# A change to a kernel

A Trainium2 kernel in Tile. Each change is traced through the code before it is run; then its result is given, and at the end why.

## The inputs

From the reference program:

~~~python
D_MODEL = 1024
BATCH = 1
SEQ = 256
DEPTH = 2
N_HEADS = 16
HEAD_DIM = D_MODEL // N_HEADS
N_KV_GROUPS = 4
HEADS_PER_GROUP = N_HEADS // N_KV_GROUPS
N_BRANCH = 3
CMP_LEN = 32
CMP_STRIDE = 16
CMP_HIDDEN = 4 * HEAD_DIM
SLC_LEN = 64
SLC_TOP_N = 16
WINDOW = 512
Q_BLOCK = 64
D_FF = 2816
CONV_WIDTH = 3
RMS_EPS = 1e-6
NEG_INF = -1e30
FORCE_SCORE = 1e30
kernel_name = "yoco_shortconv_nsa_macaron_trunk"
_drawn_inputs = setup_inputs
def setup_inputs(seed: int = 0) -> dict:
    key = jax.random.key(seed)
    ks = jax.random.split(key, 20)
    f32 = jnp.float32
    D = D_MODEL
    n_a = DEPTH // 2
    n_b = DEPTH - n_a
    kv_cols = N_BRANCH * 2 * N_KV_GROUPS * HEAD_DIM
    def dense(k, shape, fan_in):
        return jax.random.normal(k, shape, f32) * fan_in ** -0.5
    def small(k, shape, s):
        return jax.random.normal(k, shape, f32) * s
    return {
        "x": jax.random.normal(ks[0], (BATCH, SEQ, D), f32),
        "c": jax.random.normal(ks[1], (BATCH, D), f32),
        "ada_w": dense(ks[2], (DEPTH, D, 9 * D), D),
        "ada_b": small(ks[3], (DEPTH, 9 * D), 0.01),
        "norm_g": 1.0 + small(ks[4], (DEPTH, 3, 2, D), 0.05),
        "ffn_w_in": dense(ks[5], (DEPTH, 2, D, 2 * D_FF), D),
        "ffn_w_out": dense(ks[6], (DEPTH, 2, D_FF, D), D_FF),
        "a_w_in": dense(ks[7], (n_a, D, 3 * D), D),
        "a_conv": dense(ks[8], (n_a, CONV_WIDTH, D), CONV_WIDTH),
        "a_w_out": dense(ks[9], (n_a, D, D), D),
        "kv_norm_g": 1.0 + small(ks[10], (D,), 0.05),
        "kv_ada_w": dense(ks[11], (D, 2 * D), D),
        "kv_ada_b": small(ks[12], (2 * D,), 0.01),
        "kv_w": dense(ks[13], (D, kv_cols), D),
        "cmp_pos": small(ks[14], (2, CMP_LEN, HEAD_DIM), 0.1),
        "cmp_w1": dense(ks[15], (2, CMP_LEN * HEAD_DIM, CMP_HIDDEN), CMP_LEN * HEAD_DIM),
        "cmp_w2": dense(ks[16], (2, CMP_HIDDEN, HEAD_DIM), CMP_HIDDEN),
        "b_w_in": dense(ks[17], (n_b, D, N_HEADS * HEAD_DIM + N_BRANCH * N_HEADS), D),
        "b_w_out": dense(ks[18], (n_b, N_HEADS * HEAD_DIM, D), N_HEADS * HEAD_DIM),
    }
def setup_inputs(seed=0):
    import zlib
    import numpy as np
    out = dict(_drawn_inputs(seed))
    spreads = {}
    factors = {'ada_b': 2.838, 'kv_norm_g': 3.079, 'kv_ada_b': 8.0, 'cmp_pos': 9.158}
    for name, (base, spread) in spreads.items():
        noise = np.random.default_rng([zlib.crc32(name.encode()), seed]).standard_normal(out[name].shape)
        drawn = base * np.exp(spread * noise) if base else spread * noise
        out[name] = jnp.asarray(drawn.astype(out[name].dtype))
    for name, factor in factors.items():
        out[name] = (out[name] * factor).astype(out[name].dtype)
    return out
~~~

## The kernel

This version passes the check below. Parts that the changes do not touch are left out, as marked.

~~~python
from contextlib import ExitStack
import numpy as np
import concourse.bass as bass
import concourse.tile as tile
from concourse import mybir
from concourse._compat import with_exitstack
F32 = mybir.dt.float32
F32R = mybir.dt.float32r
AF = mybir.ActivationFunctionType
OP = mybir.AluOpType
AX = mybir.AxisListType
D = 1024
S = 256
KC = 8
FC = 22
NH = 16
EPS = 1e-6
ADA = [(1, 0, 2), (4, 3, 5), (7, 6, 8), (19, 18, None), (10, 9, 11), (13, 12, 14), (16, 15, 17)]
class Trunk:
    RAW = 3
    UNITS = 6
    GEM = 3
    G_FFN = (1.5, 1.5, 1.5, 0.45)
    G_CONV = 0.75
    G_KV = 1.25
    G_ATT = 1.5
    def __init__(self, ctx, tc, aps):
        self.tc, self.nc, self.a = tc, tc.nc, aps
        self.const = ctx.enter_context(tc.tile_pool(name="const", bufs=1))
        self.wp = ctx.enter_context(tc.tile_pool(name="wp", bufs=1))
        self.tmp = ctx.enter_context(tc.tile_pool(name="tmp", bufs=2))
        self.ps = ctx.enter_context(tc.tile_pool(name="ps", bufs=1, space=bass.MemoryType.PSUM))
        self.gp = ctx.enter_context(tc.tile_pool(name="gp", bufs=1))
        self.big = ctx.enter_context(ExitStack())
        ctx.enter_context(tc.manual_schedule())
    def quarter(self):
        return self.wp.tile([128, 1024], F32, name="quarter", bufs=5)
    def swap(self, name):
        self.big.close()
        self.pool = self.big.enter_context(self.tc.tile_pool(name=name, bufs=1))
        return self.pool
    def w_init(self):
        a = self.a
        p = self.plan = []
        def half(name, src, h, pool="A"):
            p.append((src, [(*name, 2 * h + i) for i in range(2)], pool, 1024))
        def wi(n, b, h, pool="A"):
            half(("wi", n, b), a["wi"][n, b, h], h, pool)
        def wo(n, b):
            p.append((a["wo"][n, b], [("wo", n, b, i) for i in range(2)], "B", 1024))
        def ffn(n, late, pools="AAAB"):
            if not late:
                for i in range(4):
                    wi(n, i // 2, i % 2, pools[i])
                wo(n, 0)
                wi(n, 2, 0)
                wi(n, 2, 1)
            for b in range(2, 10):
                wi(n, b + 1, 0)
                if late and b == 2:
                    wo(n, 0)
                wo(n, b - 1)
                wi(n, b + 1, 1)
            wo(n, 9)
            wo(n, 10)
        def cv(j, h, pool="A"):
            half(("cv", j), a["cv"][j, h], h, pool)
        wi(0, 2, 0), wi(0, 2, 1)
        ffn(0, True)
        for j in range(6):
            cv(j, 0)
# ... lines 72 to 75 left out
        half(("ao",), a["ao"][3], 3)
        ffn(1, False, "ABAA")
        for h in range(2):
            half(("vv",), a["vv"][h], h)
        for h in range(2):
            half(("kk",), a["kk"][h], h, "AB"[h])
        for i in range(2):
            half(("kw", i), a["kw"][i], 0, "B")
        ffn(2, False, "AABA")
        for h in range(2):
            half(("q0",), a["q0"][h], h)
        p.append((a["bg"], [("bg", 0)], "A", 384))
        p.extend((a["w1"][i], [], None, 2048) for i in range(4))
        for i in range(2):
            half(("q1", i), a["q1"][i], 0)
        for i in range(4):
            half(("bo",), a["bo"][i], i, "AAAB"[i])
        ffn(3, False, "BAAA")
        self.units = [(i, u) for i, q in enumerate(p) for u in range(len(q[1]))]
        self.whole = [i for i, q in enumerate(p) if not q[1]]
        self.raw, self.spl = {}, {}
        self.n_dma = self.n_spl = 0
    def w_dma(self, upto):
        while self.n_dma < min(upto, len(self.plan)):
            src, keys, _, n = self.plan[self.n_dma]
            t = self.wp.tile([128, 2048], F32, name="raw", bufs=self.RAW)
            w = n * max(len(keys), 1)
            self.nc.sync.dma_start(t[:, :w], src)
            self.raw[self.n_dma] = t
            self.n_dma += 1
    def fwd(self, n, g=0.0):
        nc = self.nc
        todo = []
        for i, u in self.units[self.n_spl:self.n_spl + n]:
            keys, pool, w = self.plan[i][1:]
            self.w_dma(i + 1)
            raw = self.raw[i][:, u * w:u * w + w]
            pl, bufs, tag = (self.wp, self.UNITS, "A") if pool == "A" else (self.pool, 4, "B")
            hi = pl.tile([128, 1024], F32R, name="whi" + tag, bufs=bufs)
            lo = pl.tile([128, 1024], F32R, name="wlo" + tag, bufs=bufs)
            nc.scalar.activation(hi[:, :w], raw, AF.Copy)
            self.spl[keys[u]] = (hi, lo)
            todo.append((i, u == len(keys) - 1, hi[:, :w], lo[:, :w], raw))
            self.n_spl += 1
        for i, last, hi, lo, raw in todo:
            self.pump(g / len(todo))
            nc.vector.tensor_sub(lo, raw, hi.bitcast(F32))
            if last:
                self.raw.pop(i)
                self.w_dma(i + 1 + self.RAW)
        if not todo:
            self.pump(g)
    def w_whole(self):
        i = self.whole.pop(0)
        self.w_dma(i + 1)
        def free():
            self.raw.pop(i)
            self.w_dma(i + 1 + self.RAW)
        return self.raw[i], free
    def unit(self, *key):
        while key not in self.spl:
            self.fwd(1)
        return self.spl[key]
    def g_init(self):
        o = []
        for sc, sh, gt in ADA:
            o += [(m, k) for k in range(KC) for m in (sc, sh)]
            if gt is not None:
                o += [(gt, k) for k in range(KC)]
        self.g_order = o
        self.g_raw = {}
        self.n_gd = self.n_g = 0
        self.credit = 0.0
        self.g_count = dict.fromkeys(range(20), 0)
        self.g_done = set()
    def g_dma(self, upto):
        while self.n_gd < min(upto, len(self.g_order)):
            i = self.n_gd % 11
            if self.n_gd < 16 and i < 8:
                t = self.pool.tile([128, D], F32R, name="whiB" if i < 4 else "wloB", bufs=4).bitcast(F32)
            else:
                t = self.gp.tile([128, D], F32, name="graw", bufs=self.GEM)
            self.nc.sync.dma_start(t, self.a["ada"][self.n_gd])
            self.g_raw[self.n_gd] = t
            self.n_gd += 1
# ... lines 161 to 166 left out
        self.nc.vector.scalar_tensor_tensor(w, w, 1.0, self.sc, op0=OP.mult, op1=OP.mult,
                                            accum_out=self.mod[:, m, k:k + 1])
# ... lines 169 to 190 left out
    def g_need(self, m):
        while m not in self.g_done:
            self.g_step()
    def pump(self, rate):
        self.credit += rate
        while self.credit >= 1:
            self.g_step()
            self.credit -= 1
    def bank(self, name="in"):
        return self.ps.tile([128, 512], F32, name=name, bufs=2)
    def mm3(self, out, xh, xl, wh, wl, start, stop):
        mm = self.nc.tensor.matmul
        mm(out, xh, wh, start=start, stop=False, skip_group_check=True)
        mm(out, xh, wl, start=False, stop=False, skip_group_check=True)
        mm(out, xl, wh, start=False, stop=stop, skip_group_check=True)
    def prod(self, name, t, o=None, us=range(4)):
        o = o or self.bank()
        ts = slice(t * 128, t * 128 + 128)
        for u in us:
            wh, wl = self.unit(*name, u)
            for k in (2 * u, 2 * u + 1):
                sl = slice(k % 2 * 512, k % 2 * 512 + 512)
                self.mm3(o, self.hx[:, k, 0, ts], self.hx[:, k, 1, ts], wh[:, sl], wl[:, sl], k == 0, k == KC - 1)
            if t:
                self.spl.pop((*name, u))
        return o
    def prod_out(self, t, rows, first, last, each=None):
        ts = slice(t * 128, t * 128 + 128)
        if first:
            self.y[t] = [self.ps.tile([128, 512], F32, name="y", bufs=4) for _ in range(2)]
        un = [self.unit(*key) for _, key in rows]
        for c in range(2):
            sl = slice(c * 512, c * 512 + 512)
            for i, (h, _) in enumerate(rows):
                self.mm3(self.y[t][c], h[:, 0, ts], h[:, 1, ts], un[i][0][:, sl], un[i][1][:, sl],
                         first and i == 0, last and i == len(rows) - 1)
            if each:
                each(c)
        if t:
            for _, key in rows:
                self.spl.pop(key)
    def turned(self, src, n):
        o = self.bank("tr")
        for i in range(n):
            self.nc.tensor.transpose(o[:, i * 128:i * 128 + 128], src[:, i * 128:i * 128 + 128], self.ident)
        return o[:, :n * 128].rearrange("p (n t) -> p n t", n=n)
    def hilo(self, h, src):
        self.nc.scalar.activation(h[0], src, AF.Copy)
        self.nc.vector.tensor_sub(h[1], src, h[0].bitcast(F32))
    def row_of(self, m):
        self.g_need(m)
        for c in range(2):
            o = self.bank("tr")
            for i in range(4):
                self.nc.tensor.transpose(o[:, i * 128:i * 128 + 128],
                                         self.mod[:, m, 4 * c + i:4 * c + i + 1].to_broadcast([128, 128]), self.ident)
            self.nc.scalar.activation(self.G[:, c * 512:c * 512 + 512], o, AF.Copy)
    def squares(self, src, name, c):
        nc = self.nc
        if c == 0:
            self.st = {**getattr(self, "st", {}), name: self.tmp.tile([128, 4], F32, name="st" + name)}
        s = self.st[name]
        nc.scalar.activation(self.tmp.tile([128, 512], F32, name="junk", bufs=1), src, AF.Square, scale=1.0 / 32,
                             accum_out=s[:, c:c + 1])
        add = lambda o, x, y, op=OP.add: nc.gpsimd.tensor_tensor(o, x, y, op=op)
        if c == 0:
            add(s[:, 2:3], s[:, 0:1], self.eps)
# ... lines 258 to 261 left out
    def mean_y(self, t, c):
        self.r[t] = self.squares(self.y[t][c], "y%d" % t, c)
    def gated(self, t, c):
        sl = slice(c * 512, c * 512 + 512)
        self.nc.vector.tensor_mul(self.Z[:, t, sl], self.y[t][c], self.G[:, sl])
    def post_x(self, t, c):
        sl = slice(c * 512, c * 512 + 512)
        x = self.X[:, t, sl]
        self.nc.vector.scalar_tensor_tensor(x, self.Z[:, t, sl], self.r[t], x, op0=OP.mult, op1=OP.add)
    def mean_x(self, t, c):
        self.r2[t] = self.squares(self.X[:, t, c * 512:c * 512 + 512], "x%d" % t, c)
    def normed(self, t, c):
        sl = slice(c * 512, c * 512 + 512)
        self.nc.vector.tensor_scalar(self.Z[:, t, sl], self.X[:, t, sl], self.r2[t], None, op0=OP.mult)
    def h_turned(self, t):
        return [self.turned(self.Z[:, t, c * 512:c * 512 + 512], 4) for c in range(2)]
    def h_split(self, t, p, ma, mb, between={}):
        nc = self.nc
        ts = slice(t * 128, t * 128 + 128)
        a, b = self.mod[:, ma, :], self.mod[:, mb, :]
        hi, lo = self.hx[:, :, 0, ts], self.hx[:, :, 1, ts]
        h = [self.tmp.tile([128, 4, 128], F32, name="h32") for _ in range(2)]
        for k in range(4):
            nc.scalar.activation(h[0][:, k, :], p[0][:, k, :], AF.Identity, bias=b[:, k:k + 1], scale=a[:, k:k + 1])
            nc.scalar.activation(hi[:, k, :], h[0][:, k, :], AF.Copy)
            if k == 0:
                nc.vector.tensor_mul(h[1], p[1], a[:, 4:8, None].to_broadcast([128, 4, 128]))
            nc.vector.tensor_sub(lo[:, k, :], h[0][:, k, :], hi[:, k, :].bitcast(F32))
            if k == 0:
                nc.vector.tensor_add(h[1], h[1], b[:, 4:8, None].to_broadcast([128, 4, 128]))
            if k in between:
                between[k]()
        nc.scalar.activation(hi[:, 4:8, :], h[1], AF.Copy)
        nc.vector.tensor_sub(lo[:, 4:8, :], h[1], hi[:, 4:8, :].bitcast(F32))
    def turn_over(self, rows, ma, mb, first, mid=None, more=(1, 2)):
        self.g_need(ma)
        self.g_need(mb)
        def each0(c):
            if c == 0 and mid:
                mid()
            self.mean_y(0, c)
            self.gated(0, c)
        def each1(c):
            if c == 0:
                for i in range(2):
                    self.post_x(0, i)
                    self.mean_x(0, i)
                self.gated(1, 0)
                self.mean_y(1, 0)
        self.prod_out(0, rows, False, True, each0)
        self.prod_out(1, rows, False, True, each1)
        self.normed(0, 0)
        self.normed(0, 1)
        self.mean_y(1, 1)
        self.gated(1, 1)
        P = lambda f, *a: lambda: f(*a)
        self.h_split(0, self.h_turned(0), ma, mb, {1: P(self.post_x, 1, 0), 2: P(self.post_x, 1, 1)})
        for i in range(2):
            self.mean_x(1, i)
        first[0]()
        self.fwd(more[0])
        self.normed(1, 0)
        self.normed(1, 1)
        self.fwd(more[1])
        first[1]()
        p = self.h_turned(1)
        first[2]()
        self.h_split(1, p, ma, mb)
        first[3]()
    def ffn_pool(self):
        self.swap("fp")
    def H_tile(self):
        return self.pool.tile([128, 2, 2, S], F32R, name="H", bufs=4)
    def evac_in(self, o):
        nc = self.nc
        sg = self.tmp.tile([128, 256], F32, name="sg")
        ht = self.tmp.tile([128, 256], F32, name="ht", bufs=4)
        nc.scalar.activation(sg, o[:, 0:256], AF.Silu)
        nc.vector.tensor_mul(ht, o[:, 256:512], sg)
        return ht
    def turn_in(self, ht, H, t):
        ts = slice(t * 128, t * 128 + 128)
        o = self.turned(ht, 2)
        return lambda: self.hilo((H[:, :, 0, ts], H[:, :, 1, ts]), o)
    def rows(self, n, b):
        return [(self.Hs[b][:, i], ("wo", n, b, i)) for i in range(2)]
    def pair(self, name, evac):
        o = {}
        def p0():
            o[0] = self.prod((*name, 0), 0)
        def p1():
            evac(0, 0, o.pop(0))
            o[1] = self.prod((*name, 1), 0, None, range(1))
        def p2():
            self.prod((*name, 1), 0, o[1], range(1, 4))
        def p3():
            evac(1, 0, o.pop(1))
        return p0, p1, p2, p3
    def ffn_first(self, n):
        self.ht = {}
        return self.pair(("wi", n), lambda b, t, o: self.ht.__setitem__((b, t), self.evac_in(o)))
    def ffn_head(self, n):
        ht = self.ht
        H = self.Hs = {b: self.H_tile() for b in range(2)}
        o = self.prod(("wi", n, 0), 1)
        self.fwd(2)
        for b in range(2):
            self.turn_in(ht[b, 0], H[b], 0)()
        ht[0, 1] = self.evac_in(o)
        o = self.prod(("wi", n, 1), 1)
        self.fwd(2)
        self.turn_in(ht[0, 1], H[0], 1)()
        ht[1, 1] = self.evac_in(o)
        self.y = [None, None]
        self.prod_out(0, self.rows(n, 0), True, False)
        self.fwd(2)
        self.turn_in(ht[1, 1], H[1], 1)()
        self.prod_out(1, self.rows(n, 0), True, False)
    def ffn(self, n, mg, nxt, first=None):
        g = self.G_FFN[n]
        Hs = self.Hs
        wait = [1]
        if first is not None:
            wait = [0, 1]
            self.y = [None, None]
        new = first is not None
        for b in range(2, 11):
            last = b == 10
            o = self.prod(("wi", n, b), 0) if first is None else first
            first = None
            self.fwd(3 if last else 2, g)
            h0 = self.evac_in(o)
            o = self.prod(("wi", n, b), 1)
            self.fwd(3 if last else 2 * len(wait), g)
            h1 = self.evac_in(o)
            H = Hs[b] = self.H_tile()
            self.turn_in(h0, H, 0)()
            if last:
                self.fwd(3)
                return nxt(self.rows(n, 9) + self.rows(n, 10), lambda: self.turn_in(h1, H, 1)())
            for i, q in enumerate(wait):
                self.prod_out(0, self.rows(n, q), new and i == 0, False)
            e = self.turn_in(h1, H, 1)
            self.fwd(1, g / 2)
            e()
            self.fwd(1, g / 2)
            for i, q in enumerate(wait):
                self.prod_out(1, self.rows(n, q), new and i == 0, False)
                Hs.pop(q)
            new = False
            wait = [b]
            if b == 7:
                self.row_of(mg)
    def conv_first(self):
        nc = self.nc
        y1 = self.Z.rearrange("p t c -> p (t c)").rearrange("p (k t) -> p k t", k=KC)
        V = {}
        Hs = self.Hs = {}
        zero = self.tmp.tile([128, 16], F32, name="zero", bufs=1)[:, 0:2]
        nc.vector.memset(zero, 0.0)
        then = self.then = {}
        def evac(j, t, o):
            ts = slice(t * 128, t * 128 + 128)
            q, p = divmod(j, 3)
            if p < 2:
                cs = self.tmp.tile([128, 256], F32, name="sg")
                vt = self.tmp.tile([128, 256], F32, name="ht", bufs=4)
                nc.scalar.activation(cs, o[:, 0:256], AF.Copy)
                nc.vector.tensor_mul(vt, o[:, 256:512], cs)
                def f():
                    tr = self.turned(vt, 2)
                    if t == 0:
                        V[j] = self.quarter()[:, :2 * (2 + S)].rearrange("p (i t) -> p i t", i=2)
                        nc.vector.tensor_copy(V[j][:, :, 0:2], zero[:, None, :].to_broadcast([128, 2, 2]))
                    v = V[j]
                    nc.scalar.activation(v[:, :, 2 + t * 128:130 + t * 128], tr, AF.Copy)
                    if t:
                        for i in range(2):
# ... lines 440 to 446 left out
            else:
                bm = self.quarter()
                bs, m = bm[:, :512], bm[:, 512:].rearrange("p (i t) -> p i t", i=4)
                nc.scalar.activation(bs, o, AF.Copy)
                def f():
                    tr = self.turned(bs, 4)
                    nc.vector.tensor_mul(m, tr, y1[:, 4 * q:4 * q + 4, ts])
                    for i in range(2):
                        if t == 0:
                            Hs[2 * q + i] = self.H_tile()
                        H = Hs[2 * q + i]
                        self.hilo((H[:, :, 0, ts], H[:, :, 1, ts]), m[:, 2 * i:2 * i + 2, :])
# ... lines 459 to 461 left out
    def conv(self, nxt):
        g = self.G_CONV
        Hs, evac, then = self.Hs, self.evac, self.then
        self.y = [None, None]
        o = self.prod(("cv", 0), 1)
        self.fwd(2, g)
        then[0, 0]()
        then[1, 0]()
        evac(0, 1, o)
        o = self.prod(("cv", 1), 1)
        self.fwd(2, g)
        then[0, 1]()
        evac(1, 1, o)
        for j in range(2, 6):
            o = self.prod(("cv", j), 0)
            self.fwd(3 if j in (2, 3) else 2, g)
            then[j - 1, 1]()
            evac(j, 0, o)
            o = self.prod(("cv", j), 1)
            self.fwd(3 if j in (2, 3) else 2, g)
            then[j, 0]()
            evac(j, 1, o)
            if j == 4:
                self.row_of(5)
        rows = lambda a, b: [(Hs[k // 2][:, k % 2], ("ao", k)) for k in range(a, b)]
        self.prod_out(0, rows(0, 4), True, False)
        self.fwd(2, g)
        then[5, 1]()
        self.prod_out(1, rows(0, 4), True, False)
        self.fwd(2)
        return nxt(rows(4, 8), None)
    def proj(self, name):
        o = self.bank().rearrange("p (c t) -> p c t", c=2)
        mm = self.nc.tensor.matmul
        for u in range(2):
            wh, wl = self.unit(*name, u)
            for k in range(4 * u, 4 * u + 4):
                for c in range(2):
                    sl = slice((k % 4 * 2 + c) * 128, (k % 4 * 2 + c) * 128 + 128)
                    hh, hl = self.hx[:, k, 0, :], self.hx[:, k, 1, :]
                    self.mm3(o[:, c, :], wh[:, sl], wl[:, sl], hh, hl, k == 0 and c == 0, k == KC - 1)
            self.spl.pop((*name, u))
        return o
    def kv_evac(self, b, t, o):
        nc = self.nc
        if b == 0:
            nc.scalar.activation(self.VN[:, t], o.rearrange("p (b k) -> p b k", b=2), AF.Copy)
            return
        ks = self.tmp.tile([128, 4, 128], F32, name="h32")
        nc.scalar.activation(ks.rearrange("p n t -> p (n t)"), o, AF.Copy)
        def f():
            tr = self.turned(ks.rearrange("p n t -> p (n t)"), 4)
            nc.scalar.activation(self.KT[:, :, :, t * 128:t * 128 + 128], tr.rearrange("p (b a) t -> p b a t", b=2),
                                 AF.Copy)
        self.then[t] = f
    def kv_first(self):
        v = lambda t, **k: t.rearrange("p (a b c) -> p a b c", **k)
        self.KT = v(self.quarter(), a=2, b=2)
        self.VN = v(self.quarter(), a=2, b=2)
        self.BD = self.quarter().rearrange("p (a b) -> p a b", a=8)
        self.KC = self.const.tile([128, 2, 32], F32, name="KC")
        self.then = {}
        o = {}
        def p0():
            o[0] = self.prod(("vv",), 0)
        def p1():
            self.kv_evac(0, 0, o[0])
            o[1] = self.prod(("kk",), 0, None, range(1))
        def p2():
            self.prod(("kk",), 0, o[1], range(1, 4))
        def p3():
            self.kv_evac(1, 0, o[1])
        return p0, p1, p2, p3
    def kv_block(self, e):
        nc = self.nc
        b = self.proj(("kw", e))
        self.fwd(2)
        T2 = self.H_tile().rearrange("p a b t -> p (a b) t").bitcast(F32)
        kc = self.BD[:, 4 * e:4 * e + 4].rearrange("p (a b) n -> p a (b n)", a=2)
# ... lines 541 to 546 left out
        return T2
    def kv_side(self, first):
        g = self.G_KV
        T2 = [self.kv_block(0)]
        self.then[0]()
        self.pump(g)
        o = self.prod(("vv",), 1)
        self.fwd(2)
        self.kv_evac(0, 1, o)
        self.pump(g)
        T2.append(self.kv_block(1))
        self.g_need(10)
        self.g_need(9)
        p = self.h_turned(0)
        o = self.prod(("kk",), 1)
        self.h_split(0, p, 10, 9)
        self.fwd(2)
        self.kv_evac(1, 1, o)
        first[0]()
        self.fwd(2)
        self.then[1]()
        p = self.h_turned(1)
        first[1]()
        self.h_split(1, p, 10, 9)
        first[2]()
        first[3]()
        self.bT = [self.blocks_of(e, T2[e]) for e in range(2)]
    def blocks_of(self, e, T2):
        bT = self.quarter()[:, :960].rearrange("p (j g n) -> p j g n", j=16, g=4)
        for g in range(4):
            src = T2[:, g, :]
            ov = bass.AP(tensor=src.tensor, offset=src.offset, ap=[list(src.ap[0]), [2, 16], [16, 15]])
            self.nc.vector.tensor_add(bT[:, :, g, :], ov, self.pos[:, e, :, None].to_broadcast([128, 16, 15]))
        return bT
    def compress(self, e):
# ... lines 582 to 591 left out
        def then():
            hd = self.pool.tile([128, S], F32, name="hd", bufs=2)
            nc.scalar.activation(hd[:60], o[:60], AF.Gelu_apprx_tanh)
            self.hid[e] = hd
        return then
    def cmp_hidden(self):
        nc = self.nc
        self.hT = []
        for e in range(2):
            o = self.bank("tr")[:, :120].rearrange("p (i n) -> p i n", i=2)
            for i in range(2):
                nc.tensor.transpose(o[:, i, :], self.hid[e][:60, i * 128:i * 128 + 128], self.ident[:60, :60])
            t = self.pool.tile([128, 2, 60], F32, name="hT", bufs=2)
            nc.vector.tensor_copy(t, o)
            self.hT.append(t)
    def cmp_keys(self):
# ... lines 608 to 617 left out
        for a in range(2):
            rep = self.pool.tile([128, 2, 4, 32], F32, name="rep", bufs=2)
# ... lines 620 to 625 left out
    def cmp_values(self):
        nc = self.nc
        vp = self.bank("tr")[:, :128].rearrange("p (a d) -> p a d", a=2)
        for a in range(2):
            for i in range(2):
                nc.tensor.matmul(vp[:, a, :], self.rep[a][:, i].rearrange("p c n -> p (c n)"), self.w2[:, i, 128:192],
                                 start=a == 0 and i == 0, stop=a == 1 and i == 1, skip_group_check=True)
        for a in range(2):
            nc.vector.tensor_mul(self.BD[:, 4 * a:4 * a + 4].rearrange("p c (h d) -> p (c h) d", h=2),
                                 vp[:, a, None, :].to_broadcast([128, 8, 64]),
                                 self.rmask[:, :, None].to_broadcast([128, 8, 64]))
    def att_pool(self):
        nc = self.nc
        ap = self.swap("ap")
        self.cst = cs = ap.tile([128, self.a["cst"].shape[1]], F32, name="cst")
        nc.sync.dma_start(cs, self.a["cst"])
        self.w2 = ap.tile([128, 2, 192], F32, name="w2")
# ... lines 643 to 647 left out
        self.Q = ap.tile([128, KC, S], F32, name="q")
        self.G3 = ap.tile([128, 2, 3, 16], F32, name="G3")
        self.hid = {}
    def q_evac(self, t, o):
        qs = self.pool.tile([128, 512], F32, name="qs", bufs=2)
        self.nc.scalar.activation(qs, o, AF.Copy, scale=-0.125)
        def then():
            tr = self.turned(qs, 4)
            self.nc.scalar.activation(self.Q[:, 0:4, t * 128:t * 128 + 128], tr, AF.Copy)
        return then
    def q_first(self):
        o = {}
        def p0():
            o[0] = self.prod(("q0",), 0)
        def p1():
            self.att_pool()
            o[1] = self.q_evac(0, o[0])
            o[2] = self.compress(0)
            self.pump(2)
        def p2():
            o[3] = self.compress(1)
        def p3():
            o[2]()
            o[3]()
            self.pump(3)
            self.then = o[1]
        return p0, p1, p2, p3
    def q_half(self, i, u):
        if u == 0:
            self.qo = self.bank().rearrange("p (c t) -> p c t", c=2)
        wh, wl = self.unit("q1", i - 2, u)
        for k in range(4 * u, 4 * u + 4):
            for c in range(2):
                sl = slice((k % 4 * 2 + c) * 128, (k % 4 * 2 + c) * 128 + 128)
                self.mm3(self.qo[:, c, :], wh[:, sl], wl[:, sl], self.hx[:, k, 0, :], self.hx[:, k, 1, :],
                         k == 0 and c == 0, k == KC - 1)
        self.spl.pop(("q1", i - 2, u))
        if u:
            self.nc.scalar.activation(self.Q[:, 2 * i:2 * i + 2, :], self.qo, AF.Copy, scale=-0.125)
    def gates(self):
# ... lines 688 to 694 left out
        g = self.pool.tile([128, S], F32, name="gt")
        nc.scalar.activation(g[:48], o, AF.Copy)
        def then():
            o = self.bank("tr")[:, :96].rearrange("p (t h) -> p t h", t=2)
            for t in range(2):
                nc.tensor.transpose(o[:, t, :], g[:48, t * 128:t * 128 + 128], self.ident[:48, :48])
            gv = self.G3.rearrange("p t b h -> p t (b h)")
            nc.scalar.activation(gv, o, AF.Exp, scale=-1.0)
            nc.vector.tensor_scalar(gv, gv, 1.0, None, op0=OP.add)
            nc.vector.reciprocal(gv, gv)
        return then
    def cmp_scores(self, a):
        nc = self.nc
        self.co = self.bank()[:, :S].rearrange("p (t c n) -> p t c n", t=2, c=4)
        for t in range(2):
            for c in range(4):
                nc.tensor.matmul(self.co[:, t, c, :], self.Q[:, 4 * a + c, t * 128:t * 128 + 128], self.KC[:, a, :],
                                 start=t == 0 and c == 0, stop=t == 1 and c == 3, skip_group_check=True)
    def cmp_soft(self, a):
        nc = self.nc
        sf = self.small[:, 2, :]
        s = sf.rearrange("p (a b) -> p a b", a=16)
        nc.vector.tensor_sub(sf, self.biasc[:, a * S:a * S + S], self.co.rearrange("p t c n -> p (t c n)"))
        m = self.pool.tile([128, 16], F32, name="cm", bufs=2)
        l = self.pool.tile([128, 16], F32, name="cl", bufs=2)
        nc.vector.tensor_reduce(m, s, axis=AX.X, op=OP.max)
        nc.vector.tensor_sub(s, s, m[:, :, None].to_broadcast([128, 16, 16]))
        nc.scalar.activation(sf, sf, AF.Exp)
        return lambda: self.cmp_norm(a, sf, s, m, l)
    def cmp_norm(self, a, sf, s, m, l):
        nc = self.nc
        nc.vector.tensor_reduce(l, s, axis=AX.X, op=OP.add)
        nc.vector.tensor_scalar(l, l, 1e-30, None, op0=OP.max)
        nc.vector.reciprocal(m, l)
        nc.vector.tensor_mul(l.rearrange("p (t c) -> p t c", t=2), m.rearrange("p (t c) -> p t c", t=2),
                             self.G3[:, :, 0, 8 * a:8 * a + 8])
        for t in range(2):
            nc.vector.tensor_scalar(l[:, 8 * t:8 * t + 8], l[:, 8 * t:8 * t + 8], self.someok[:, t:t + 1], None, op0=OP.mult)
        nc.vector.tensor_mul(s, s, l[:, :, None].to_broadcast([128, 16, 16]))
        self.cp = sf
    def cmp_trans(self, a):
        if a == 0:
            self.PcT = self.pool.tile([128, 2, S], F32, name="PcT")
        self.nc.scalar.activation(self.PcT[:, a, :].rearrange("p (n t) -> p n t", n=2), self.turned(self.cp, 2), AF.Copy)
    def heads(self):
# ... lines 740 to 744 left out
        def scores(i):
            c, h = divmod(i, 2)
            p = slice(64 * h, 64 * h + 64)
            s1, s0 = (self.ps.tile([128, 512], F32, name="y", bufs=4)[:, :n].rearrange("p (b k) -> p b k", b=2)
                      for n in (512, 256))
            for br in range(2):
                mm(s1[:, br, :], self.Q[p, c, 128:256], self.KT[p, br, c // 4, :], start=br == 0, stop=br == 1,
                   skip_group_check=True)
            for br in range(2):
                mm(s0[:, br, :], self.Q[p, c, 0:128], self.KT[p, br, c // 4, 0:128], start=br == 0, stop=br == 1,
                   skip_group_check=True)
            st[i] = (s0, s1)
        p3 = ap.tile([128, 512], F32, name="p3")
        self.small = ap.tile([128, 3, S], F32, name="small")
        def p_of(i):
            if i % 4 < 2:
                p = zb[:, i % 4 * 768:i % 4 * 768 + 768]
                p0, p1 = p[:, 512:], p[:, :512]
            else:
                p0 = self.small[:, i % 2, :]
                p1 = zb[:, 1536:] if i % 4 == 2 else p3
            return p0.rearrange("p (b k) -> p b k", b=2), p1.rearrange("p (b k) -> p b k", b=2)
        def bias(i):
            c, h = divmod(i, 2)
            head = (2 * (c // 4) + h) * 4 + c % 4
            st["b", i] = ap.tile([128, S], F32, name="bias", bufs=5)
            nc.scalar.activation(st["b", i], self.dist, AF.Copy, scale=2.0 ** (-8.0 * (head + 1) / NH))
        def soft_a(i):
            s0, s1 = st.pop(i)
            bs = st.pop(("b", i))
            mn = ap.tile([128, 2, 2], F32, name="mn", bufs=4)
            l = ap.tile([128, 2, 2], F32, name="ml", bufs=4)
            p0, p1 = p_of(i)
            for t, (s, p, b) in enumerate(((s0, p0, bs[:, 128:]), (s1, p1, bs))):
                for br in range(2):
                    nc.vector.tensor_tensor_reduce(p[:, br, :], s[:, br, :], b, 1.0, 3e38, OP.add, OP.min, mn[:, t, br:br + 1])
                    nc.scalar.activation(p[:, br, :], p[:, br, :], AF.Exp, bias=mn[:, t, br:br + 1], scale=-1.0,
                                         accum_out=l[:, t, br:br + 1])
            st[i] = (p0, p1, l)
        def soft_b(i):
            p0, p1, l = st[i]
            w = ap.tile([128, 2, 2], F32, name="mw", bufs=4)
            nc.vector.reciprocal(w, l)
            nc.vector.tensor_mul(w, w, self.G3[:, :, 1:3, i])
            for t, p in enumerate((p0, p1)):
                for br in range(2):
                    nc.vector.tensor_scalar(p[:, br, :], p[:, br, :], w[:, t, br:br + 1], None, op0=OP.mult)
        def trans(i):
            p0, p1, _ = st.pop(i)
            T = ap.tile([128, 2, 384], F32, name="T", bufs=3)
            for br in range(2):
                o = self.bank("tr")[:, :384]
                nc.tensor.transpose(o[:, 0:128], p0[:, br, :], self.ident)
                nc.tensor.transpose(o[:, 128:256], p1[:, br, 0:128], self.ident)
                nc.tensor.transpose(o[:, 256:384], p1[:, br, 128:256], self.ident)
                nc.scalar.activation(T[:, br, :], o, AF.Copy)
            st[i] = T
        def pv(c):
            o = self.bank()[:, :S]
            T = [st.pop(2 * c + h) for h in range(2)]
            for br in range(2):
                for n, at in ((0, 0), (1, 128)):
                    for h in range(2):
                        g = 2 * (c // 4) + h
                        mm(o[64 * h:64 * h + 64, at:], self.VN[:, n, br, g * 64:g * 64 + 64],
                           T[h][:, br, 2 * at:256 + at], start=br == 0 and n == 0, stop=False, skip_group_check=True)
            mm(o, self.BD[:, c, :], self.PcT[:, c // 4, :], start=False, stop=True, skip_group_check=True)
            return c, o
        def evac_hi(c, o):
            nc.scalar.activation(self.hx[:, c, 0, :], o, AF.Copy)
        def evac_lo(c, o):
            nc.vector.tensor_sub(self.hx[:, c, 1, :], o, self.hx[:, c, 0, :].bitcast(F32))
# ... lines 817 to 829 left out
        soft_a(2)
        done = fin = None
        for i in range(NH):
            if done:
                evac_hi(*done)
            trans(i)
            if i in (2, 3):
                self.q_half(3, i - 2)
            if i in (2, 9):
                self.cmp_trans(i // 9)
            if i + 1 < NH:
                soft_b(i + 1)
            if i + 3 < NH:
                soft_a(i + 3)
            if done:
                evac_lo(*done)
                done = None
            if i in (0, 6):
                fin = self.cmp_soft(i // 6)
            if i + 4 < NH:
                bias(i + 4)
            if i in (0, 7):
                fin()
            if i and i % 2 == 0:
                done = pv(i // 2 - 1)
            if i == 4:
                self.cmp_scores(1)
            if i + 4 < NH:
                scores(i + 4)
            if i < 4 or i in (12, 14):
                self.fwd(1)
        done = pv(NH // 2 - 1)
        evac_hi(*done)
        evac_lo(*done)
    def nsa(self, nxt):
        g = self.G_ATT
        o = self.prod(("q0",), 1)
        self.then()
        self.cmp_hidden()
        then = self.q_evac(1, o)
        gates = self.gates()
        self.cmp_keys()
        then()
        gates()
        self.cmp_values()
        self.fwd(2)
        self.heads()
        self.y = [None, None]
        self.ffn_pool()
        self.row_of(14)
        rows = lambda a, b: [(self.hx[:, k], ("bo", k)) for k in range(a, b)]
        self.prod_out(0, rows(0, 4), True, False)
        self.fwd(4, g)
        self.prod_out(1, rows(0, 4), True, False)
        self.fwd(2, 2 * g)
        return nxt(rows(4, 8), None)
    def end(self, rows, mid):
        nc = self.nc
        def out(t, c):
            tr = self.turned(self.X[:, t, c * 512:c * 512 + 512], 4)
            o = self.tmp.tile([128, 4, 128], F32, name="h32")
            if c:
                nc.vector.tensor_copy(o, tr)
            else:
                nc.scalar.activation(o, tr, AF.Copy)
            nc.sync.dma_start(self.a["out"][:, 4 * c:4 * c + 4, t * 128:t * 128 + 128], o)
        def each0(c):
            if c == 0:
                mid()
            self.mean_y(0, c)
            self.gated(0, c)
        def each1(c):
            if c == 0:
                self.post_x(0, 0)
                self.post_x(0, 1)
            self.mean_y(1, c)
            self.gated(1, c)
        self.prod_out(0, rows, False, True, each0)
        self.prod_out(1, rows, False, True, each1)
        for t in range(2):
            for c in range(2):
                if t:
                    self.post_x(1, c)
                out(t, c)
    def start(self):
        nc, a, c = self.nc, self.a, self.const
        self.X = c.tile([128, 2, D], F32, name="x")
        self.Z = c.tile([128, 2, D], F32, name="z")
        self.hx = c.tile([128, KC, 2, S], F32R, name="hx")
        self.G = c.tile([128, D], F32, name="g")
        self.sc = self.gp.tile([128, D], F32, name="sc")
        self.mod = c.tile([128, 20, 8], F32, name="mod")
        self.eps = c.tile([128, 1], F32, name="eps")
        self.mhalf = c.tile([128, 16], F32, name="mhalf")[:, 0:1]
        sm = c.tile([128, a["sm"].shape[1]], F32, name="sm")
        self.ident = sm[:, 320:448]
        self.r, self.r2 = [None, None], [None, None]
        cc = a["c"]
        nc.sync.dma_start(self.sc, bass.AP(tensor=cc.tensor, offset=cc.offset, ap=[[0, 128], [1, D]]))
        for t in range(2):
            nc.sync.dma_start(self.X[:, t], a["x"][:, t])
        nc.sync.dma_start(sm, a["sm"])
        wf = []
        raw = []
        self.g_dma(2)
        for k in range(KC):
            if k < KC - 1:
                self.g_dma(2 * k + 4)
            if k >= 6:
                w = self.quarter()
            else:
                if k % 2 == 0:
                    raw.append(self.wp.tile([128, 2048], F32, name="raw", bufs=self.RAW))
                w = raw[-1][:, k % 2 * 1024:k % 2 * 1024 + 1024]
            nc.sync.dma_start(w, a["wf"][k])
            wf.append(w)
        self.w_dma(3)
        self.modb = sm[:, 0:160].rearrange("p (m k) -> p m k", m=20)
        self.ng = sm[:, 160:256].rearrange("p (l s e k) -> p l s e k", l=2, s=3, e=2)
        self.kvg = sm[:, 256:264]
        self.cw = sm[:, 264:288].rearrange("p (t k) -> p t k", t=3)
        self.pos = sm[:, 288:320].rearrange("p (e j) -> p e j", e=2)
        nc.vector.memset(self.eps, EPS)
        nc.vector.memset(self.mhalf, -0.5)
        nc.scalar.activation(self.sc, self.sc, AF.Silu)
        one = c.tile([128, KC], F32, name="one")
        nc.vector.tensor_scalar(one, self.modb[:, 1, :], 1.0, None, op0=OP.add)
        for t in range(2):
            for h in range(2):
                self.r2[t] = self.squares(self.X[:, t, h * 512:h * 512 + 512], "x%d" % t, h)
        for t in range(2):
            for h in range(2):
                self.normed(t, h)
        xT = [self.ps.tile([128, 512], F32, name="y", bufs=4) for _ in range(4)]
        for t in range(2):
            for k in range(KC):
                at = k % 2 * 256 + t * 128
                nc.tensor.transpose(xT[k // 2][:, at:at + 128], self.Z[:, t, k * 128:k * 128 + 128], self.ident)
        wave = [[self.bank("tr" if b else "in") for _ in range(2)] for b in range(2)]
        for k in range(KC):
            self.g_step()
# ... lines 971 to 975 left out
            h = self.tmp.tile([128, 4, 128], F32, name="h32").rearrange("p n t -> p (n t)")[:, :S]
# ... lines 977 to 980 left out
            for b in range(2):
                for t in range(2):
                    nc.tensor.matmul(wave[b][t], h[:, t * 128:t * 128 + 128], wf[k][:, b * 512:b * 512 + 512],
                                     start=k == 0, stop=k == KC - 1, skip_group_check=True)
        self.g_done |= {0, 1}
        self.g_dma(16 + self.GEM)
        self.Hs = {b: self.H_tile() for b in range(2)}
        ht = {}
        for t in range(2):
            self.fwd(2)
            for b in range(2):
                ht[b, t] = self.evac_in(wave[b][t])
        first = self.prod(("wi", 0, 2), 0)
        for b in range(2):
            for t in range(2):
                self.turn_in(ht[b, t], self.Hs[b], t)()
        return first
    def run(self):
        self.w_init()
        self.g_init()
        self.ffn_pool()
        first = self.start()
        def over(first, ma, mb, **more):
            return lambda rows, mid: self.turn_over(rows, ma, mb, first(), mid, **more)
        self.ffn(0, 2, over(self.conv_first, 4, 3), first)
        self.conv(over(lambda: self.ffn_first(1), 7, 6, more=(2, 2)))
        self.ffn_head(1)
        self.ffn(1, 8, over(self.kv_first, 19, 18, more=(1, 4)))
        self.kv_side(self.ffn_first(2))
        self.ffn_head(2)
        self.ffn(2, 11, over(self.q_first, 13, 12, more=(0, 0)))
        self.nsa(over(lambda: self.ffn_first(3), 16, 15, more=(2, 2)))
        self.ffn_head(3)
        self.ffn(3, 17, self.end)
@with_exitstack
def trunk_kernel(ctx, tc, aps):
    t = Trunk(ctx, tc, aps)
    t.run()
    t.big.close()
def lay(inp):
# ... lines 1021 to 1027 left out
    steps = []
    for sc, sh, gt in ADA:
        steps += [ada[m, k] for k in range(KC) for m in (sc, sh)]
        if gt is not None:
            steps += [ada[gt, k] for k in range(KC)]
    r["ada"] = np.stack(steps)
# ... lines 1034 to 1037 left out
    def cols512(w, parts):
        v = w.reshape(2, 4, 128, -1).transpose(0, 2, 1, 3)
        return ca(np.stack([np.concatenate([v[..., o:o + n] for o, n in p], -1) for p in parts])).reshape(len(parts), 2, 128, 2048)
    def cols256(w, pairs):
        v = w.reshape(KC, 128, -1).transpose(1, 0, 2)
        return ca(np.stack([np.concatenate([v[:, :, o:o + 128] for o in p], -1) for p in pairs])).reshape(len(pairs), 128, 2048)
    def rows2(w):
        return ca(w.reshape(-1, 2, 128, D).transpose(0, 2, 1, 3)).reshape(-1, 128, 2 * D)
    F = FC * 128
# ... lines 1047 to 1049 left out
    r["wf"] = ca(v.transpose(1, 3, 2, 0, 4)).reshape(KC, 128, 1024)
    r["wo"] = rows2(f["ffn_w_out"].reshape(-1, D)).reshape(4, 11, 128, 2 * D)
    aw = f["a_w_in"][0]
    cu = [((D + p * 256, 256), (2 * D + p * 256, 256)) for p in range(4)]
# ... lines 1054 to 1090 left out
def kernel(**inputs):
    import concourse.bacc as bacc
    from concourse.bass_utils import run_bass_kernel_spmd
    arrays = {f"in_{n}_dram": v for n, v in lay(inputs).items()}
    nc = bacc.Bacc("TRN2", target_bir_lowering=False, num_devices=1)
    aps = {n[3:-5]: nc.dram_tensor(n, v.shape, mybir.dt.from_np(v.dtype), kind="ExternalInput").ap()
           for n, v in arrays.items()}
    aps["out"] = nc.dram_tensor("out_0_dram", (128, KC, S), F32, kind="ExternalOutput").ap()
# ... lines 1099 to 1104 left out
~~~

## The check

Each version is built for the chip and then run in the instruction-level simulator with its race detector on. The run must end, and the outputs must be finite and agree with the reference within bounds. A version can fail by a data race, a semaphore race, a deadlock, NaN or inf, wrong values, a read of memory that it has not written, or a refusal by the build. The simulator fills memory that was never written with NaN and refuses most reads of bytes that still belong to an earlier tile. Tile gives a tile its slot at its first write; tiles of one tag take their slots in the order in which the code first writes them, while other ready work may be reordered; a deadlock over slots is found when the kernel is built.

## Change 1, to the kernel above

~~~diff
--- before.py
+++ after.py
@@ -20,10 +20,10 @@
     RAW = 3
     UNITS = 6
     GEM = 3
-    G_FFN = (1.5, 1.5, 1.5, 0.45)
-    G_CONV = 0.75
+    G_FFN = (1.65, 1.65, 1.6, 0.45)
+    G_CONV = 1.25
     G_KV = 1.25
-    G_ATT = 1.5
+    G_ATT = 1.0
     def __init__(self, ctx, tc, aps):
         self.tc, self.nc, self.a = tc, tc.nc, aps
         self.const = ctx.enter_context(tc.tile_pool(name="const", bufs=1))
@@ -47,7 +47,7 @@
         def wi(n, b, h, pool="A"):
             half(("wi", n, b), a["wi"][n, b, h], h, pool)
         def wo(n, b):
-            p.append((a["wo"][n, b], [("wo", n, b, i) for i in range(2)], "B", 1024))
+            p.append((a["wo"][n, b], [("wo", n, b, i) for i in range(2)], "A" if b == 10 else "B", 1024))
         def ffn(n, late, pools="AAAB"):
             if not late:
                 for i in range(4):
@@ -293,7 +293,7 @@
                 between[k]()
         nc.scalar.activation(hi[:, 4:8, :], h[1], AF.Copy)
         nc.vector.tensor_sub(lo[:, 4:8, :], h[1], hi[:, 4:8, :].bitcast(F32))
-    def turn_over(self, rows, ma, mb, first, mid=None, more=(1, 2)):
+    def turn_over(self, rows, late, ma, mb, first, mid=None, more=(1, 2)):
         self.g_need(ma)
         self.g_need(mb)
         def each0(c):
@@ -309,7 +309,7 @@
                 self.gated(1, 0)
                 self.mean_y(1, 0)
         self.prod_out(0, rows, False, True, each0)
-        self.prod_out(1, rows, False, True, each1)
+        self.prod_out(1, late + rows, False, True, each1)
         self.normed(0, 0)
         self.normed(0, 1)
         self.mean_y(1, 1)
@@ -378,7 +378,7 @@
         self.turn_in(ht[1, 1], H[1], 1)()
         self.prod_out(1, self.rows(n, 0), True, False)
     def ffn(self, n, mg, nxt, first=None):
-        g = self.G_FFN[n]
+        rate = self.G_FFN[n]
         Hs = self.Hs
         wait = [1]
         if first is not None:
@@ -387,6 +387,7 @@
         new = first is not None
         for b in range(2, 11):
             last = b == 10
+            g = 0 if last or first is not None else rate
             o = self.prod(("wi", n, b), 0) if first is None else first
             first = None
             self.fwd(3 if last else 2, g)
@@ -398,7 +399,7 @@
             self.turn_in(h0, H, 0)()
             if last:
                 self.fwd(3)
-                return nxt(self.rows(n, 9) + self.rows(n, 10), lambda: self.turn_in(h1, H, 1)())
+                return nxt(self.rows(n, 9) + self.rows(n, 10), self.rows(n, 8), lambda: self.turn_in(h1, H, 1)())
             for i, q in enumerate(wait):
                 self.prod_out(0, self.rows(n, q), new and i == 0, False)
             e = self.turn_in(h1, H, 1)
@@ -406,8 +407,9 @@
             e()
             self.fwd(1, g / 2)
             for i, q in enumerate(wait):
-                self.prod_out(1, self.rows(n, q), new and i == 0, False)
-                Hs.pop(q)
+                if q < 8:
+                    self.prod_out(1, self.rows(n, q), new and i == 0, False)
+                    Hs.pop(q)
             new = False
             wait = [b]
             if b == 7:
@@ -487,9 +489,9 @@
         self.prod_out(0, rows(0, 4), True, False)
         self.fwd(2, g)
         then[5, 1]()
-        self.prod_out(1, rows(0, 4), True, False)
+        self.prod_out(1, rows(0, 3), True, False)
         self.fwd(2)
-        return nxt(rows(4, 8), None)
+        return nxt(rows(4, 8), rows(3, 4), None)
     def proj(self, name):
         o = self.bank().rearrange("p (c t) -> p c t", c=2)
         mm = self.nc.tensor.matmul
@@ -839,31 +841,32 @@
                 self.cmp_trans(i // 9)
             if i + 1 < NH:
                 soft_b(i + 1)
+            if i in (1, 6):
+                fin()
             if i + 3 < NH:
                 soft_a(i + 3)
             if done:
                 evac_lo(*done)
                 done = None
-            if i in (0, 6):
-                fin = self.cmp_soft(i // 6)
+            if i in (0, 5):
+                fin = self.cmp_soft(i // 5)
             if i + 4 < NH:
                 bias(i + 4)
-            if i in (0, 7):
-                fin()
             if i and i % 2 == 0:
                 done = pv(i // 2 - 1)
             if i == 4:
                 self.cmp_scores(1)
             if i + 4 < NH:
                 scores(i + 4)
-            if i < 4 or i in (12, 14):
-                self.fwd(1)
+            if i in (3, 13, 14):
+                self.fwd(2 if i == 14 else 1)
         done = pv(NH // 2 - 1)
         evac_hi(*done)
         evac_lo(*done)
     def nsa(self, nxt):
         g = self.G_ATT
         o = self.prod(("q0",), 1)
+        self.fwd(3)
         self.then()
         self.cmp_hidden()
         then = self.q_evac(1, o)
@@ -880,10 +883,10 @@
         rows = lambda a, b: [(self.hx[:, k], ("bo", k)) for k in range(a, b)]
         self.prod_out(0, rows(0, 4), True, False)
         self.fwd(4, g)
-        self.prod_out(1, rows(0, 4), True, False)
-        self.fwd(2, 2 * g)
-        return nxt(rows(4, 8), None)
-    def end(self, rows, mid):
+        self.prod_out(1, rows(0, 3), True, False)
+        self.fwd(4, 2 * g)
+        return nxt(rows(4, 8), rows(3, 4), None)
+    def end(self, rows, late, mid):
         nc = self.nc
         def out(t, c):
             tr = self.turned(self.X[:, t, c * 512:c * 512 + 512], 4)
@@ -905,7 +908,7 @@
             self.mean_y(1, c)
             self.gated(1, c)
         self.prod_out(0, rows, False, True, each0)
-        self.prod_out(1, rows, False, True, each1)
+        self.prod_out(1, late + rows, False, True, each1)
         for t in range(2):
             for c in range(2):
                 if t:
@@ -925,7 +928,8 @@
         self.ident = sm[:, 320:448]
         self.r, self.r2 = [None, None], [None, None]
         cc = a["c"]
-        nc.sync.dma_start(self.sc, bass.AP(tensor=cc.tensor, offset=cc.offset, ap=[[0, 128], [1, D]]))
+        cr = self.quarter()[0:1, :]
+        nc.sync.dma_start(cr, bass.AP(tensor=cc.tensor, offset=cc.offset, ap=[[0, 1], [1, D]]))
         for t in range(2):
             nc.sync.dma_start(self.X[:, t], a["x"][:, t])
         nc.sync.dma_start(sm, a["sm"])
@@ -951,7 +955,13 @@
         self.pos = sm[:, 288:320].rearrange("p (e j) -> p e j", e=2)
         nc.vector.memset(self.eps, EPS)
         nc.vector.memset(self.mhalf, -0.5)
-        nc.scalar.activation(self.sc, self.sc, AF.Silu)
+        ones = self.tmp.tile([128, 256], F32, name="sg")[0:1, 0:128]
+        nc.vector.memset(ones, 1.0)
+        for h in range(2):
+            o = self.bank("tr")
+            sl = slice(h * 512, h * 512 + 512)
+            nc.tensor.matmul(o, ones, cr[:, sl], start=True, stop=True)
+            nc.scalar.activation(self.sc[:, sl], o, AF.Silu)
         one = c.tile([128, KC], F32, name="one")
         nc.vector.tensor_scalar(one, self.modb[:, 1, :], 1.0, None, op0=OP.add)
         for t in range(2):
@@ -1001,7 +1011,7 @@
         self.ffn_pool()
         first = self.start()
         def over(first, ma, mb, **more):
-            return lambda rows, mid: self.turn_over(rows, ma, mb, first(), mid, **more)
+            return lambda rows, late, mid: self.turn_over(rows, late, ma, mb, first(), mid, **more)
         self.ffn(0, 2, over(self.conv_first, 4, 3), first)
         self.conv(over(lambda: self.ffn_first(1), 7, 6, more=(2, 2)))
         self.ffn_head(1)
~~~

### Trace

1. The diff, hunk by hunk:
   - Pump rates `G_FFN`, `G_CONV` and `G_ATT` change.
   - `wo` with `b == 10` moves from tag B (4 slots in `self.pool`) to tag A (6 slots in `wp`).
   - `turn_over` and `end` gain `late`, prepended to the rows of `prod_out(1, ...)`.
   - `ffn` pumps nothing at `b == 10` and in the first trip of block 0. It skips `prod_out(1)` for q = 8 and passes `rows(n, 8)` as `late`.
   - `conv` and `nsa` hold back row 3 of their first four for t = 1.
   - `heads` moves `fin`, `cmp_soft(1)` and the `fwd` calls. `nsa` gets `fwd(3)` early and `fwd(4, 2 * g)` later.
   - `start` loads `c` into one partition of a `quarter` and spreads it with a ones matmul through two "tr" banks into `self.sc`.
   - `over` passes `late` on.

2. Pump rates. Could a modulation row be read before it exists? `turn_over` begins with `self.g_need(ma)` and `self.g_need(mb)`, and `row_of` calls `self.g_need(m)`. The rates therefore only move work in time. `g_step` is left out in part.

3. Sums in `ffn`. At b=8, `wait` is [7] and both halves run. At b=9, q=8 runs for t=0 only and `Hs[8]` stays in the dictionary. At b=10, t=0 adds rows 9 and 10, and t=1 adds 8, 9 and 10. `prod_out` pops keys only under `if t`, so ("wo", n, 8, i) is still in `spl`. Each product is added once, with stop on the last. H tiles 8, 9 and 10 are live, three of 4 slots. Values hold.

4. `conv` and `nsa`. t=1 gets rows 0-2, then `late` row 3, then rows 4-7. `start` was true only for row 0. `turn_over` guards `mid` with `if c == 0 and mid`, so None is harmless.

5. `start`. `cr` is a quarter; with the two wf quarters that makes three of 5 slots. `ones` is [1, 128], memset before use, and `cr[:, sl]` is [1, 512], so the output is [128, 512], exactly one 2 KiB bank. TensorE reads SBUF and writes PSUM, and ScalarE may read PSUM (the Trainium skill, PSUM page). Both halves of `self.sc` are written before the gate steps multiply by it. The "tr" banks are released before the wave takes them. No fault.

6. `heads`. At i=0 `cmp_soft(0)` runs, and at i=1 `fin()` sets `self.cp`, read by `cmp_trans(0)` at i=2. `cmp_scores(1)` at i=4 precedes `cmp_soft(1)` at i=5; `fin()` at i=6 precedes `cmp_trans(1)` at i=9, and `pv(4)` comes at i=10. `small[:, 2, :]` is rewritten at i=5, after its transpose at i=2. The order closes. Lines 817 to 829 are left out.

7. Slots in `nsa`. Units split up to the end of `heads`: 3 + 2 + 1 + 1 + 2 = 9, that is four of q1 and bo 0-4. `fwd(4, g)` adds bo 5 (A reaches 6), bo 6-7 and one wi unit (B reaches 3). `prod_out(1)` over rows 0-2 frees three A slots. The next `fwd(4)` adds one B (4) and three A (6). Both tags are exactly full, and no write waits on a later instruction.

8. Slots in `ffn`, where two B units now live longer. At `prod(("wi", n, 2), 0)` all of wi 2 has been split. Each trip from b=3 splits 2+2+1+1 = 6 units: wi(b+1) first half, wo(b-1), wi(b+1) second half. Block 0's first trip splits 8, matching the extra `wo(n, 0)`. At the start of b=10, A holds four wi 10 units and B holds the two wo 8 units, formerly already freed.

9. b=10 for n=1:
   - The first `fwd(3)` takes wo 9 (B = 4) and wo 10's first unit (A = 5). B is the reason for moving wo 10.
   - `prod(..., 1)` frees four A slots, leaving 1.
   - The second `fwd(3)` takes wo 10's second unit and two of vv (A = 4).
   - The third `fwd(3)` takes two more of vv and the first of kk, which `"AB"[h]` puts in A. That asks for 7 slots of `UNITS = 6`.
   
   Before the change the same place held 5. For n=2 the fifth following unit is `bg`, also "A", again 7. For n=0 some pools are left out, but 6 held units plus 5 new ones make 11 against 6 + 4 slots, so either tag overflows.

10. When does a slot return? The held A tiles are wo 10 and the next phase's units. The latter are last read at `first[0]()` or later; wo 10 is last read in `prod_out(1, late + rows, ...)`. That product reads H of block 10 at t=1, written by `self.hilo(...)` in `mid()`, a ScalarE copy coded after the seventh unit's `nc.scalar.activation(hi[:, :w], raw, AF.Copy)`. In code order, ScalarE stops at the seventh unit, `hilo` never runs, the TensorE product never finishes, and no slot is freed: a cycle. Within t=1, column half c=0 already reaches wo 10, so the release of wo 8 does not help either.

11. Can the scheduler step around it? The waiting `hilo` does not need the seventh unit, so a scheduler free to move ready ScalarE work ahead would pass. The printed code enters `tc.manual_schedule()`, which points to issue as written, and the Trainium skill makes ScalarE's queue strict FIFO (PSUM page). The passing code does make forward slot waits on the sync queue (`g_dma`, `w_dma(3)`), but those close no cycle. The traced ScalarE unit counts there stay within 6 and 4. This is the one uncertain point.

12. Weighing. The sums, the broadcast of `c` and the reordered softmax hold. The seventh tag-A unit at b=10 waits on a release that lies behind a later ScalarE instruction, in blocks 1 and 2 by count and in block 0 by total. With order kept as written, the build should find that cycle; if ready ScalarE work may overtake it, the version would pass. The forecast is a deadlock over slots, with moderate confidence.

Verdict before the run: it deadlocks (chance of passing: 42 in 100).

### Result

The version deadlocked.

~~~text
DeadlockException: Deadlock detected!
Tile whiA_1587 (needed by I-1589, InstActivation from kernel.py::116) is waiting for a slot of tag 'whiA' (without tag= or offset=, a tile's tag is its name) of pool 'wp' (bufs=6); all of that tag's slots are held by whiA_1518, whiA_1555, whiA_1558, whiA_1561, whiA_1581, whiA_1584.
Tile raw_1761 (needed by I-1762, InstDMACopy from kernel.py::103) is waiting for a slot of tag 'raw' (without tag= or offset=, a tile's tag is its name) of pool 'wp' (bufs=3); all of that tag's slots are held by raw_1565, raw_1569, raw_1592.
If the tiles on a line above must be live at the same time, raise bufs= for their tag or give some of them another tag.
  line 1109, in kernel: with tile.TileContext(nc) as tc:
~~~

## Trying a fix

Steps 9 and 10 found it. `whiA_1587` is the seventh tag-A unit, the third of the last `fwd(3)` at `b == 10`. `whiA_1518` and `whiA_1555` are likely `wo` 10's pair, the other four holders the next phase's units. The `raw_1761` line likely follows from that stall.

~~~diff
--- before.py
+++ after.py
@@ -294,5 +294,5 @@
         nc.scalar.activation(hi[:, 4:8, :], h[1], AF.Copy)
         nc.vector.tensor_sub(lo[:, 4:8, :], h[1], hi[:, 4:8, :].bitcast(F32))
-    def turn_over(self, rows, late, ma, mb, first, mid=None, more=(1, 2)):
+    def turn_over(self, rows, late, ma, mb, first, mid=None, more=(2, 2)):
         self.g_need(ma)
         self.g_need(mb)
@@ -399,5 +399,5 @@
             self.turn_in(h0, H, 0)()
             if last:
-                self.fwd(3)
+                self.fwd(2)
                 return nxt(self.rows(n, 9) + self.rows(n, 10), self.rows(n, 8), lambda: self.turn_in(h1, H, 1)())
             for i, q in enumerate(wait):
@@ -1016,8 +1016,8 @@
         self.conv(over(lambda: self.ffn_first(1), 7, 6, more=(2, 2)))
         self.ffn_head(1)
-        self.ffn(1, 8, over(self.kv_first, 19, 18, more=(1, 4)))
+        self.ffn(1, 8, over(self.kv_first, 19, 18, more=(2, 4)))
         self.kv_side(self.ffn_first(2))
         self.ffn_head(2)
-        self.ffn(2, 11, over(self.q_first, 13, 12, more=(0, 0)))
+        self.ffn(2, 11, over(self.q_first, 13, 12, more=(1, 0)))
         self.nsa(over(lambda: self.ffn_first(3), 16, 15, more=(2, 2)))
         self.ffn_head(3)
~~~

With `fwd(2)` tag A holds two `wo` 10 units and four of the next phase, exactly 6, and `hilo` in `mid()` can run. The fifth unit follows in `turn_over` after `prod_out(1, ...)`, so the totals of 8, 10 and 5 before `first[1]()` stay in blocks 0, 1 and 2. `bg` is still split before `att_pool`. Left open are full tags in `conv` and `nsa` and a fault hidden behind the first, which keeps the odds short of certain. Chance of passing: 82 in 100.

The patched version passed the check.

The run confirms that the patch builds and passes; it was not run on a chip. It cures the fault: the last `fwd` at `b == 10` no longer asks tag A for a seventh slot, and the row held back, wo 10 in tag A and the new rates stay. It gives up splitting one unit of the next phase ahead of `turn_over`'s products. The three `more` edits were not tested alone, so their need is not proven, `more=(1, 0)` for `bg` included.

## Why change 1 failed

A split unit waits in ScalarE's queue for a slot, so every release it waits for must be reachable without a ScalarE instruction coded behind it. The refusal by the build shows that the ordering does not carry the later `hilo` past the blocked copy. Before the change `wo` 10 lay in tag B, whose `wo` 8 slots were already free, and tag A kept one slot spare.

On a chip. The build stops while the instructions are being ordered, so no program exists and nothing reaches a chip.

The trace in hindsight. The forecast was right. Steps 9 and 10 decided it, and they hold. One detail of step 8 is false, without bearing on the verdict: its split pattern does not hold in block 3, where the printed `fwd` calls from block 2's wo 10 to the end of `ffn_head(3)` split at least 5 + 9 + 8 + 4 + 6 = 32 units against the 31 up to wi 2, so at the start of b = 10 tag B also holds a unit of wo 9. The result settles step 11's doubt, which guessed from `tc.manual_schedule()`: the ScalarE `hilo` did not overtake the blocked copy. It also settles step 9's open tag, if block 0 is the one that stopped, as is likely: the overflow is in A. The failing build does not show how blocks 1 and 2 would have fared; the patched version passes with all of them. Steps 2 and 6 touched left-out lines of `g_step` and `heads`. The changes that steps 3 to 7 cleared remain in the patched version, which passed.

To carry over. When a tile is moved to another slot tag, or its last reader is delayed, recount its tag at every prefetch call before that last reader. Then, where `tc.manual_schedule()` keeps the order as written, check whether the write that would wait precedes, on its own engine, an instruction which that reader needs.
